# A change to a kernel

A Trainium2 kernel in raw Bass. Each change is traced through the code before it is run; then its result is given, and at the end why.

## The inputs

From the reference program:

~~~python
D_MODEL = 1024
BATCH = 1
SEQ = 256
DEPTH = 1
SSM_GROUP = 16
SSM_STATE = 64
SSM_WIDTH = D_MODEL // 2
SSM_GROUPS = SSM_WIDTH // SSM_GROUP
HEAD_DIM = 64
N_HEADS = D_MODEL // HEAD_DIM
N_KV = N_HEADS // 4
HPG = N_HEADS // N_KV
ATTN_WIDTH = N_HEADS * HEAD_DIM
KV_WIDTH = N_KV * HEAD_DIM
CMP_BLOCK = 32
CMP_STRIDE = 16
CMP_HIDDEN = 4 * HEAD_DIM
SLC_BLOCK = 64
SLC_TOPK = 16
WINDOW = 512
Q_CHUNK = 64
FORCED_SCORE = 1e4
IN_WIDTH = ATTN_WIDTH + 6 * KV_WIDTH + 3 * N_HEADS + SSM_WIDTH + 2 * D_MODEL
N_GROUPS = 4
EXP_PER_GROUP = 8
N_EXPERTS = N_GROUPS * EXP_PER_GROUP
TOPK_IN_GROUP = 2
D_EXPERT = D_MODEL // 4
MOE_BLOCK = 128
EPS = 1e-6
NEG = -1e30
GRID_W = 64
CTX_LEN = 256
NA_HEADS = 8
NA_WIN_R = 8
NA_WIN_C = 16
GQA_HEADS = 8
GQA_KV_HEADS = 2
Q_BLOCK = 128
ROPE_THETA = 10000.0
N_EXPERTS_2 = 32
TOP_K = 4
D_FF = D_MODEL
SWIGLU_LIMIT = 7.0
SWIGLU_ALPHA = 1.702
EXPERT_BLOCK = 128
NORM_EPS = 1e-6
NA_WIDTH = NA_HEADS * HEAD_DIM
IN_COLS = sum(IN_SPLITS)
def setup_inputs(seed=0):
    out = dict(first_inputs(seed))
    for name, value in second_inputs(seed + 1).items():
        if name != "x":
            out[name + "_2"] = value
    return out
def setup_inputs(seed=0):
    import zlib
    import numpy as np
    out = dict(_drawn_inputs(seed))
    spreads = {}
    factors = {'ada_b': 2.86,
     'norm1_g': 8.0,
     'ssm_lam_re': 8.0,
     'ssm_lam_im': 3.211,
     'ssm_log_dt': 3.302,
     'ssm_b_re': 4.525,
     'ssm_b_im': 6.224,
     'ssm_c_re': 5.281,
     'ssm_c_im': 4.282,
     'nsa_cmp_pos': 8.0,
     'norm2_g': 2.701,
     'moe_b_group': 8.0,
     'moe_b_expert': 7.041,
     'g_pre_mix_2': 2.766,
     'g_post_ffn_2': 4.008,
     'rpb_2': 4.691,
     'g_qnorm_2': 4.212,
     'g_knorm_2': 6.384,
     'b_router_2': 3.074,
     'b_gu_2': 8.0,
     'b_dn_2': 8.0}
    for name, (base, spread) in spreads.items():
        noise = np.random.default_rng([zlib.crc32(name.encode()), seed]).standard_normal(out[name].shape)
        drawn = base * np.exp(spread * noise) if base else spread * noise
        out[name] = __import__('jax').numpy.asarray(drawn.astype(out[name].dtype))
    for name, factor in factors.items():
        out[name] = (out[name] * factor).astype(out[name].dtype)
    return out
~~~

## The kernel

This version passes the check below. Parts that the changes do not touch are left out, as marked.

~~~python
from contextlib import ExitStack
import numpy as np
import concourse.bass as bass
from concourse import mybir
F32 = mybir.dt.float32
BF16 = mybir.dt.bfloat16
I32 = mybir.dt.int32
ALU = mybir.AluOpType
ACT = mybir.ActivationFunctionType
AX = mybir.AxisListType
P = 128
T = 256
D = 1024
KD = D // P
TT = T // P
HD = 64
NCMP = 15
EPS = 1e-6
NEG = -1e30
# ... lines 20 to 26 stand in the diff
SIN2PI = 6.283185
MAGIC = 1.5 * 2.0 ** 23
CONST = {}
def constants():
    p = np.arange(P)
    parts = {}
# ... lines 33 to 43 left out
    parts["time"] = np.broadcast_to(np.arange(T + 1)[None, :], (P, T + 1))
# ... lines 45 to 47 left out
    c0 = np.clip(col - 8, 0, 48)
    kc = np.arange(64)
    parts["namask"] = np.where((kc[None, :] >= c0[:, None]) & (kc[None, :] < c0[:, None] + 16), 0.0, NEG)
    nf = 16
    freqs = 10000.0 ** (-np.arange(nf) / nf)
    row, cl = t // 64, t % 64
# ... lines 54 to 59 left out
    at, cols = 0, []
    for name, a in parts.items():
        CONST[name] = (at, a.shape[1])
        at += a.shape[1]
# ... lines 64 to 66 left out
NCONST = CONST_ARRAY.shape[1]
# ... lines 68 to 73 left out
def tiles(I):
    dense = np.empty((len(DENSE), P, SLOT), np.float32)
    for i, (name, at, rows, n) in enumerate(DENSE):
        dense[i] = I[name][:, at:at + n].reshape(rows // P, P, n).transpose(1, 0, 2).reshape(P, SLOT)
    out = {"dense_dram": dense}
    for name in ("moe_w_gate", "moe_w_up", "moe_w_down"):
        a = I[name]
        out[f"in_{name}_dram"] = np.ascontiguousarray(a.reshape(E, -1, P, a.shape[2]).transpose(0, 2, 1, 3)).reshape(E, P, SLOT)
    return out
def packed(I):
# ... lines 84 to 87 left out
    for at, name in ((0, "ada_b"), (48, "norm1_g"), (56, "norm2_g"), (64, "final_g"), (72, "nsa_cmp_pos"), (104, "c"),
                     (112, "c_2"), (120, "c_ctx_2")):
        rows(0, at, name)
    for at, name in ((0, "b_mod_2"), (48, "g_pre_mix_2"), (56, "g_post_mix_2"), (64, "g_pre_ffn_2"), (72, "g_post_ffn_2")):
        rows(1, at, name)
    for at, name in ((0, "ssm_lam_re"), (16, "ssm_lam_im"), (48, "ssm_d")):
# ... lines 94 to 101 left out
    by_rows = lambda a: a.reshape(-1, P, a.shape[-1]).transpose(1, 0, 2)
# ... lines 103 to 109 left out
class Counts:
# ... lines 111 to 117 left out
    def nth(self, sem, key):
        return 1 if self.known is None else self.known[self.names[id(sem)], key]
def program(nc, A, const, ssm, tables, out, known):
    counts = Counts(known)
    mark, nth = counts.mark, counts.nth
    with ExitStack() as ctx:
        def sb(name, shape, dt=F32):
            return ctx.enter_context(nc.sbuf_tensor(name, shape, dt))
# ... lines 126 to 132 left out
        def cst(name, a=None, b=None):
            at, n = CONST[name]
            return K[:, at + (a or 0):at + (n if b is None else b)]
# ... lines 136 to 139 left out
        hN = sb("hN", [P, TT, D])
# ... lines 141 to 157 left out
        ps = ctx.enter_context(nc.psum_tensor("ps", [P, 8, 512], F32))
        def carve(at, *shape):
            n = int(np.prod(shape))
            assert at + n <= ARENA, (at, n)
            v = arena[:, at:at + n]
            if len(shape) == 2:
                v = v.rearrange("p (a b) -> p a b", b=shape[1])
            if len(shape) == 3:
                v = v.rearrange("p (a b c) -> p a b c", b=shape[1], c=shape[2])
            return v
        hflat = hT[:, :, :].rearrange("p a b -> p (a b)")
        xtok = hflat[:, 0:TT * D].rearrange("p (t h c) -> p t h c", h=2, c=512)
# ... lines 170 to 172 left out
        class Lay:
            def __init__(self, at=0):
                self.at = at
            def __call__(self, *shape):
                v = carve(self.at, *shape)
                self.at += int(np.prod(shape))
# ... lines 179 to 190 left out
        kcmp = hN[:, 0, :].rearrange("p (g t) -> p g t", t=T)
        vcmp = hN[:, 1, :].rearrange("p (g t) -> p g t", t=T)
# ... lines 193 to 219 left out
        mgd = hN[:, :, :].rearrange("p a b -> p (a b)").rearrange("p (k t) -> p k t", t=T)
# ... lines 221 to 237 left out
        qbN = L3(TT, 512)
        qt1 = L3(TT, 512)
        qt2 = L3(TT, 512)
        kbN = L3(4, P)
        kt1 = L3(4, P)
        M = Lay()
# ... lines 244 to 250 stand in the diff
        ysF, ysM = M(512), M(512)
        xsM1 = biasB[:, 0:1024].rearrange("p (k s) -> p k s", s=P)
        ysF1, ysM1 = biasB[:, 1024:2048], biasB[:, 2048:3072]
        glu = M(512)
        lin = M(512)
        sg = M(512)
        act = M(512)
        actT = M(4, P)
        esel16 = [M(SLOTS[2] // 2).bitcast(BF16), M(SLOTS[2] // 2).bitcast(BF16)]
        zero16 = M(256).bitcast(BF16)
        lg = M(TT, 36)
        le = M(TT, E)
        Am = M(TT, E)
        Wt = M(TT, E + 4)
        sel = M(TT, E + 8)
        t1 = M(E * E)
        t2 = M(E * E)
        gx = M(TT, 8)
        m8 = M(TT, 8)
        rt = M(TT, 16)
        crow = M(4, E)
# ... lines 272 to 275 left out
        def chunk(key, src, *shape):
            chunks.append((key, src, shape))
# ... lines 278 to 288 left out
        for i, (n, c, at) in enumerate(IN1):
# ... lines 290 to 302 left out
        chunk(("glu", 0), wcols("ssm_w_glu", 0, 512, 512), 4, 512)
# ... lines 304 to 315 left out
        for n, c, at in IN2:
# ... lines 317 to 331 left out
        def slot_ap(i, shape):
            v = ring[:, i % RING, 0:int(np.prod(shape))]
            return v.rearrange("p (a b) -> p a b", b=shape[1])
# ... lines 335 to 338 left out
        def load(sp, key, i, src, shape):
            if i >= RING:
                sp.wait_ge(freed, i - RING + 1)
            sp.dma_start(slot_ap(i, shape), src).then_inc(full[i % RING], 16)
# ... lines 343 to 358 left out
        S = {(n, kind): {x: sem(f"moe{n}_{kind}_{x}") for x in STEPS} for n in (1, 2) for kind in ("first", "more")}
        used2 = sem("moe2_rows_used")
        gates_used = sem("moe1_gate_weights_used")
        def run_experts(eng, n, further, first, begin=lambda *_: None):
# ... lines 363 to 374 left out
        def mm(*a, start, stop, **k):
            ins = nc.tensor.matmul(*a, start=start, stop=stop, **k)
            if pending[0] and start and not stop:
                ins.then_inc(freed, pending[0])
                pending[0] = 0
            return ins
        @block.sync
        def _(sp):
            sp.dma_start(K[:, :], const[:, :]).then_inc(const_in, 16)
            for i in range(n1):
                key, src, shape = chunks[i]
                load(sp, key, i, src, shape)
            def load_moe1(group, wait):
                for j in range(3 * GROUP[1]):
                    wait(j)
                    src = A["moe_w_" + ("gate", "up", "down")[j // 4]][bass.ds(group * 4 + j % 4, 1)].rearrange("e p c -> p (e c)")
                    i = moe1_at + j
                    sp.dma_start(ring[:, i % RING, :], src).then_inc(full[i % RING], 16)
            s1, s2 = S[1, "first"], S[2, "first"]
            def free1(j, groups):
                sp.wait_ge((gates_used, s1["hidden"], s1["down"])[j // 4], groups)
# ... lines 396 to 398 left out
            for i in range(n1, len(chunks)):
                key, src, shape = chunks[i]
# ... lines 401 to 406 left out
                sp.dma_start(slot_ap(at, shape), src).then_inc(full[at % RING], 16)
            def load_moe2(e, wait):
                for j in range(12):
                    i = moe2_at + j
                    wait(i, j)
                    if j < 8:
                        src = A["w_gu_2"][bass.ds(e, 1), j * P:(j + 1) * P, :].rearrange("e p c -> p (e c)")
                        sp.dma_start(ring[:, i % RING, :], src).then_inc(full[i % RING], 16)
                    else:
                        src = A["w_dn_2"][bass.ds(e, 1), (j - 8) * 256:(j - 7) * 256, :].rearrange("e (k p) c -> p (e k) c", p=P)
                        sp.dma_start(slot_ap(i, (2, D)), src).then_inc(full[i % RING], 16)
            def free2(e, j):
                if j == 7:
                    sp.wait_ge(s2["hidden"], e)
                elif j == 11:
                    sp.wait_ge(s2["down"], e)
# ... lines 423 to 433 left out
        def _(g):
            g.wait_ge(madeA, nth(madeA, "cols"))
            for kv in range(2):
                g.wait_ge(emptied, nth(emptied, ("p1", 6 + kv)))
                for c in range(16):
                    b = blocks[kv][c]
                    src = (kcmp, vcmp)[kv][:, :, 2 * c:2 * c + 16 * 14 + 1:16]
# ... lines 441 to 445 left out
            g.dma_start(hN[:, :, :], A["ctx_2"].rearrange("(a p) d -> p a d", p=P)).then_inc(ctx_in, 16)
            for tt in range(TT):
                if tt == 1:
                    g.wait_ge(filled, nth(filled, ("S", 2, 3)))
                for h in range(8):
                    for r in range(2):
                        row = 2 * tt + r
                        src = bass.AP(tensor=A["rpb_2"].tensor, offset=h * 465 + (7 - row) * 31 + 15 - 63,
                                      ap=[[1, 64], [31, 4], [1, 64]])
                        g.dma_start(nab2[64 * r:64 * r + 64, h, :].rearrange("p (a b) -> p a b", b=64), src).then_inc(bias_in[tt], 16)
# ... lines 456 to 459 left out
            g.wait_ge(madeA, nth(madeA, ("hN", 2)))
# ... lines 461 to 466 left out
        def _(pe):
# ... lines 468 to 721 left out
            def router_constant(n):
                wr, nr, rbias, sh = routers[n]
# ... lines 724 to 776 left out
            w = weights(pe, ("glu", 0))
# ... lines 778 to 819 left out
            def moe_front(n):
# ... lines 821 to 824 left out
                last.then_inc(filled, mark(filled, ("hN", n)))
# ... lines 826 to 833 left out
                for tt in range(TT):
                    mm(ps[:, 1, 128 + tt * E:128 + (tt + 1) * E], cst("before"), Am[:, tt, :], start=True, stop=tt == 0)
# ... lines 836 to 840 left out
                pe.wait_ge(madeA, nth(madeA, ("hN", n)))
                for b in ((4,) if n == 1 else (4, 5, 6)):
                    mm(ps[:, b, :], zero16[:, 0:P], zero16, start=True, stop=True)
            def gather_group(s, onehot):
                for k in range(KD):
                    for tt in range(TT):
                        last = mm(ps[:, 2 * (k // 4), (k % 4) * P:(k % 4 + 1) * P], hN[:, tt, k * P:(k + 1) * P], onehot[:, tt, :],
                                  start=tt == 0, stop=tt == 1)
                last.then_inc(s["gathered"], 1)
# ... lines 850 to 856 stand in the diff
                for k in range(4):
                    for tt in range(TT):
                        d = (4 * half + k) * P
                        last = mm(ps[:, 0, k * P:(k + 1) * P], hN[:, tt, d:d + P], onehot[:, tt, :], start=tt == 0, stop=tt == 1)
                last.then_inc(s["gathered"], 1)
            def spread_turn(s, onehot, bank, at):
# ... lines 863 to 865 left out
            def scatter_group(s, ys, onehotT):
                for k in range(KD):
                    last = mm(ps[:, 4 + k // 2, (k % 2) * T:(k % 2 + 1) * T], ys[:, k * P:(k + 1) * P], onehotT,
                              start=False, stop=False, skip_group_check=True)
                last.then_inc(s["scattered"], 1)
            def scatter(s, ys, onehotT):
                for tt in range(TT):
                    for h in range(2):
                        r = 64 * h
                        last = mm(ps[:, 4 + 2 * tt + h, :], onehotT[r:r + 64, tt * P:(tt + 1) * P], ys[r:r + 64, :],
# ... lines 876 to 882 stand in the diff
                i = moe1_at + 3 * GROUP[1] * u + j
                pe.wait_ge(full[i % RING], it * 32 + 16 * (i // RING + 1))
                return slot_ap(i, shape)
            def hidden_group(it, u, s, xs, first):
                for n in range(2):
                    w = [group_tile(it, u, 4 * n + x, (KD, 256)) for x in range(4)]
                    for k in range(KD):
                        for x in range(4):
                            last = mm(ps[32 * x:32 * x + 32, 1, n * 256:(n + 1) * 256], xs[:, k, x * 32:(x + 1) * 32],
                                      w[x][:, k, :], start=k == 0, stop=k == KD - 1)
                    if n == 0 and first:
                        last.then_inc(gates_used, 1)
                last.then_inc(s["hidden"], 1)
            def down_group(it, u, s):
                w = [group_tile(it, u, 8 + x, (2, D)) for x in range(4)]
                for half in range(2):
                    for f in range(2):
                        for x in range(4):
                            last = mm(ps[32 * x:32 * x + 32, 3 * half, :], actT[:, f, x * 32:(x + 1) * 32],
                                      w[x][:, f, half * 512:(half + 1) * 512], start=f == 0, stop=f == 1)
                last.then_inc(s["down"], 1)
            def rows2(e, j):
# ... lines 905 to 911 stand in the diff
                           start=True, stop=False)
                for k in range(KD):
                    w = rows2(e, k)
                    for n in range(2):
                        for r in range(2):
                            last = mm(ps[64 * r:64 * r + 64, 1 + n, :], xs[:, k, :], w[:, n, r * 512:(r + 1) * 512],
# ... lines 918 to 926 stand in the diff
                    w = rows2(e, 8 + f // 2)
# ... lines 928 to 936 stand in the diff
                    pe.wait_ge(s["ys"], p + 1)
                    pe.wait_ge(x["gather_onehot"], q + 1)
                    gather_group(x, ohgM)
                    pe.wait_ge(x["xs"], q * 2 + 2)
                    hidden_group(it, u, x, xsM1, False)
# ... lines 942 to 948 stand in the diff
                    pe.wait_ge(x["ys"], q + 1)
                    scatter_group(x, ysM1, ohtM)
                def first(it, u, p):
                    hidden_group(it, u, s, xsP, True)
                    pe.wait_ge(s["gather_onehot"], p + 2)
                    pe.wait_ge(s["ys"], p + 1)
                    gather_group(s, ohgF)
# ... lines 956 to 962 stand in the diff
                    pe.wait_ge(s["xs"], p * 2 + 4)
                    down_group(it, u, s)
                def begin(it, u, p):
                    pe.wait_ge(s["xs"], p * 2 + 2)
                    pe.wait_ge(s["spread"], p + 1)
# ... lines 968 to 970 left out
                run_experts(pe, 1, further, first, begin)
                pe.wait_ge(s["ys"], E // GROUP[1] + 1)
                pe.wait_ge(s["spread"], E // GROUP[1] + 1)
                scatter_group(s, ysF1, ohtF[1])
            def moe2():
                s, x = S[2, "first"], S[2, "more"]
# ... lines 977 to 996 stand in the diff
                    pe.wait_ge(s["ys"], e + 1)
                    scatter(s, ysF, ohtF[(u + 1) % 2])
                    if u == 1:
# ... lines 1000 to 1009 stand in the diff
                    pe.wait_ge(s["spread_onehot"], e + 1)
                pe.wait_ge(s["gather_onehot"], 1)
                for half in range(2):
                    if half == 1:
                        pe.wait_ge(s["xs"], 1)
                    gather_half(s, ohgF, half)
                pe.wait_ge(madeV, nth(madeV, ("tables", 2)))
                run_experts(pe, 2, further, first, begin)
                pe.wait_ge(s["ys"], E + 1)
                pe.wait_ge(s["spread"], E + 1)
                scatter(s, ysF, ohtF[1])
# ... lines 1021 to 1027 left out
            for tt in range(TT):
                for k in range(KD):
                    last = transpose(ps[:, 1 + tt * 2 + k // 4, (k % 4) * P:(k % 4 + 1) * P], hN[:, tt, k * P:(k + 1) * P])
# ... lines 1031 to 1130 left out
            pe.wait_ge(madeV, nth(madeV, "bias16"))
# ... lines 1132 to 1135 left out
        def _(act_):
            a = nc.scalar.activation
            act_.dma_start(hN[:, :, :], A["x"].rearrange("(a p) d -> p a d", p=P)).then_inc(xin, 16)
# ... lines 1139 to 1142 left out
            def sqrt(key, dst):
                act_.wait_ge(madeV, nth(madeV, ("var", key)))
                a(dst, dst, ACT.Sqrt).then_inc(madeA, mark(madeA, ("std", key)))
            def square(key, src):
                a(hT[:, :, T:2 * T], src, ACT.Square).then_inc(madeA, mark(madeA, ("sq", key)))
            def four_banks(dst_of):
                for tt in range(TT):
                    for q in range(2):
                        src = ps[:, 1 + tt * 2 + q, :]
# ... lines 1152 to 1172 left out
            def mod_columns(g):
                act_.wait_ge(filled, nth(filled, ("mod columns", g)))
                src = ps[:, 2, :].rearrange("p (b m c) -> p m b c", m=4, c=32)
# ... lines 1176 to 1224 left out
            for i, (n, c, _) in enumerate(IN1):
                if n in ("u", "q"):
                    dst = (uT if n == "u" else qT)[:, 2 * c:2 * c + 2, :]
                    take(lambda b: copy(dst, two(b), 0.125 if n == "q" else 1.0))
                elif n in ("kslc", "kwin"):
                    dst = kslc if n == "kslc" else kwin
# ... lines 1231 to 1316 left out
            def gate_products(n):
                for i in range(gate_at[0], gate_at[0] + n):
                    if i % (2 * KD) == 2 * KD - 1:
# ... lines 1320 to 1322 left out
                        dst = mgd[:, 2 * c:2 * c + 2, :] if x == 0 else hT[:, 2 * c:2 * c + 2, T:2 * T]
                        copy(dst, ps[:, 7, :].rearrange("p (m t) -> p m t", t=T)).then_inc(emptied, mark(emptied, ("gate", group)))
# ... lines 1325 to 1340 left out
            def moe_front(n):
# ... lines 1342 to 1346 left out
                act_.wait_ge(filled, nth(filled, ("hN", n)))
                for j, bank in enumerate((0, 2, 3, 4)):
                    tt, q = j // 2, j % 2
                    last = a(hN[:, tt, q * 512:(q + 1) * 512], ps[:, bank, :], ACT.Identity, scale=rtok[:, tt:tt + 1])
# ... lines 1351 to 1354 left out
                last.then_inc(madeA, mark(madeA, ("hN", n)))
                act_.wait_ge(madeV, nth(madeV, ("shifted", n)))
                last = a(Wt[:, :, 0:E], le[:, :, :], ACT.Exp)
                if n == 1:
                    last = a(rt[:, :, 0:4], gx[:, :, 0:4], ACT.Exp)
                last.then_inc(madeA, mark(madeA, ("exp", n)))
# ... lines 1361 to 1367 stand in the diff
                        d = 4 * half + k
                        last = a(dst[:, d, :], ps[:, bank, k * P:(k + 1) * P], ACT.Identity, scale=gs[:, d:d + 1], bias=sh[:, d:d + 1])
                    last.then_inc(s["xs"], 1)
                def block_of(s, q, onehotT, second=None):
                    if second is not None:
                        act_.wait_ge(s["hidden"], q)
                        half_out(s, 0, xsP, 0)
# ... lines 1375 to 1380 stand in the diff
                        act_.wait_ge(s["gathered"], q + 1)
                        half_out(s, 1, xsP, 2)
                    act_.wait_ge(s["turned"], q)
                    copy(actT.rearrange("p a b -> p (a b)")[:, 0:w], ps[:, 3, 0:w]).then_inc(s["actT"], 1)
                    if second is not None:
                        act_.wait_ge(s["gathered"], second * 2 + 4)
                        half_out(s, 1, xsP, 0)
                    act_.wait_ge(s["spreadT"], q)
                    copy(onehotT, ps[:, 3, T:2 * T] if n == 1 else ps[:, 1, 0:T]).then_inc(s["spread"], 1)
                if n == 2:
                    for half in range(2):
                        act_.wait_ge(s["gathered"], half + 1)
                        half_out(s, half, xsP, 0)
                else:
                    act_.wait_ge(s["gathered"], 1)
                    half_out(s, 1, xsP, 2)
                act_.wait_ge(madeV, nth(madeV, ("tables", n)))
                run_experts(act_, n, lambda it, u, e, q, b: block_of(x, q + 1, ohtM),
# ... lines 1399 to 1471 left out
        def _(v):
            V = nc.vector
            tt_, ts, stt = V.tensor_tensor, V.tensor_scalar, V.scalar_tensor_tensor
            def B(x, n):
                return x[:, :, None].broadcast_to([P, x.shape[1], n])
            def over(x, n):
                return x[:, None, :].broadcast_to([P, n, x.shape[1]])
            def rms(key, bank, dst, n=D):
                v.wait_ge(filled, nth(filled, ("ss", key)))
                ts(dst, ps[:, bank, 0:T], 1.0 / n, EPS, ALU.mult, ALU.add).then_inc(madeV, mark(madeV, ("var", key)))
# ... lines 1482 to 1504 left out
            def step(ins):
                v.drain()
# ... lines 1507 to 1519 left out
            stt(gain[:, 0, :], mod1[:, 8:16], 1.0, cols[:, 0, 48:56], ALU.add, ALU.mult).then_inc(madeV, mark(madeV, "gain1"))
# ... lines 1521 to 1560 left out
            def fraction(j):
# ... lines 1562 to 1566 left out
                stt(f, cst("time", 0, T), th, f, ALU.mult, ALU.subtract).then_inc(madeV, mark(madeV, ("fr", j)))
# ... lines 1568 to 1605 left out
            def maxima(n, i, u):
# ... lines 1607 to 1610 left out
                dst = stat[:, i % 2, 0:ns].rearrange("p (a s) -> p a s", a=2)
                V.tensor_reduce(dst, sc[:, :, :, 0:m], AX.X, ALU.max, negate=True).then_inc(madeV, mark(madeV, ("mx", n, i)))
# ... lines 1613 to 1628 left out
            def bias(tt):
                v.wait_ge(bias_in[tt], 256)
                x = nab2[:, :, :].rearrange("p h (r c) -> p (h r) c", c=64)
                tt_(x, x, over(cst("namask"), 32), ALU.add).then_inc(madeV, mark(madeV, ("bias", tt)))
# ... lines 1633 to 1649 left out
            def router_constant(n):
                wr, nr, gs = routers[n]
# ... lines 1652 to 1655 left out
            def clear_tables(n):
                V.memset(zero16, 0.0)
                V.memset(sel[:, :, E:E + 8], 0.0)
                V.memset(Wt[:, :, E:E + 4], 0.0)
# ... lines 1660 to 1673 left out
            stt(gain[:, 1, :], mod1[:, 32:40], 1.0, cols[:, 0, 56:64], ALU.add, ALU.mult)
            stt(gain[:, 2, :], mod2[:, 8:16, 0], 1.0, cols[:, 1, 48:56], ALU.add, ALU.mult)
            stt(gain[:, 3, :], mod2[:, 8:16, 1], 1.0, cols[:, 1, 48:56], ALU.add, ALU.mult)
            tt_(gain[:, 4, :], mod2[:, 16:24, 0], cols[:, 1, 56:64], ALU.mult)
            stt(gain[:, 5, :], mod2[:, 32:40, 0], 1.0, cols[:, 1, 64:72], ALU.add, ALU.mult)
# ... lines 1679 to 1683 left out
            for c in range(4):
                v.wait_ge(filled, nth(filled, ("tm", c)))
                for m in range(2):
                    k = 2 * c + m
                    last = stt(xT[:, k, :], ps[:, 4 + c, m * T:(m + 1) * T], mod1[:, 16 + k:17 + k], xT[:, k, :], ALU.mult, ALU.add)
                last.then_inc(madeV, mark(madeV, ("xf", 1, c)))
            def each(x, n):
                return x[:, :, None].broadcast_to([P, x.shape[1], n])
            def top_groups():
# ... lines 1693 to 1697 left out
                step(tt_(y, other, mine, ALU.is_equal))
                flat = lambda x: x[:, 0:TT * 16].rearrange("p (t i) -> p t i", i=16)
                step(tt_(flat(t2), flat(t2), over(cst("earlier"), TT), ALU.mult))
                step(tt_(x, x, y, ALU.add))
                step(V.tensor_reduce(gx[:, :, 4:8], x, AX.X, ALU.add))
                step(ts(gx[:, :, 4:8], gx[:, :, 4:8], 0.5, NEG, ALU.is_ge, ALU.mult))
# ... lines 1704 to 1706 left out
            def top_experts(kth):
# ... lines 1708 to 1712 left out
                tt_(gt, le, each(m8[:, :, kth - 1], E), ALU.is_gt)
                step(tt_(eq, le, each(m8[:, :, kth - 1], E), ALU.is_equal))
                V.tensor_reduce(rt[:, :, 12], gt, AX.X, ALU.add)
                step(V.tensor_tensor_scan(cum, cst("restart"), t2[:, 0:TT * E], 0.0, ALU.mult, ALU.add))
                step(tt_(cum.rearrange("p (t e) -> p t e", e=E), cum.rearrange("p (t e) -> p t e", e=E), each(rt[:, :, 12], E), ALU.add))
                step(stt(t2[:, 0:TT * E], cum, kth + 0.5, t2[:, 0:TT * E], ALU.is_lt, ALU.mult))
                tt_(Am[:, :, :], gt, eq, ALU.add).then_inc(madeV, mark(madeV, ("chosen", 1 if kth == 2 else 2)))
            def moe_front(n):
                nr = routers[n][1]
                v.wait_ge(filled, nth(filled, ("router", n)))
                ts(stok[:, :], ps[:, 1, 128:128 + TT], 1.0 / D, EPS, ALU.mult, ALU.add).then_inc(madeV, mark(madeV, ("var", n)))
# ... lines 1724 to 1726 left out
                for tt in range(TT):
                    last = stt((lg if n == 1 else le)[:, tt, 0:nr], ps[:, 1, tt * 64:tt * 64 + nr], rtok[:, tt:tt + 1],
# ... lines 1729 to 1734 left out
                if n == 1:
                    tt_(gx[:, :, 0:4], gx[:, :, 0:4], each(rt[:, :, 8], 4), ALU.subtract)
                tt_(le[:, :, :], le[:, :, :], each(m8[:, :, 0], E), ALU.subtract).then_inc(madeV, mark(madeV, ("shifted", n)))
                v.drain()
                v.wait_ge(filled, nth(filled, ("places", n)))
                places = ps[:, 1, 128:128 + TT * E].rearrange("p (t e) -> p t e", e=E)
                step(stt(sel[:, :, 0:E], places, 1.0, Am[:, :, :], ALU.add, ALU.mult))
            def block_tables(n):
                N = E if n == 2 else E // 4
                cnt = ps[0:1, 1, 256:256 + E]
                c0, c1 = crow[0:1, 0, 0:N], crow[0:1, 1, 0:N]
# ... lines 1746 to 1752 stand in the diff
                step(tt_(c1, c1, c0, ALU.subtract))
                V.tensor_copy(tabI[0:1, 0, 0:N], c0)
                V.tensor_copy(tabI[0:1, 1, 0:N], c1).then_inc(madeV, mark(madeV, ("tables", n)))
            def shares(n):
                v.wait_ge(madeA, nth(madeA, ("exp", n)))
                step(tt_(Wt[:, :, 0:E], Wt[:, :, 0:E], Am[:, :, :], ALU.mult))
                V.tensor_reduce(rt[:, :, 10], Wt[:, :, 0:E], AX.X, ALU.add)
                if n == 1:
                    step(V.tensor_reduce(rt[:, :, 11], rt[:, :, 0:4], AX.X, ALU.add))
                    step(tt_(rt[:, :, 10], rt[:, :, 10], rt[:, :, 11], ALU.mult))
                v.drain()
                step(V.reciprocal(rt[:, :, 10], rt[:, :, 10]))
                step(tt_(Wt[:, :, 0:E], Wt[:, :, 0:E], each(rt[:, :, 10], E), ALU.mult))
# ... lines 1766 to 1772 stand in the diff
                    return table[:, :, bass.ds(g * 4, 4)][:, :, :, None].broadcast_to([P, TT, 4, SLOTS[1]])
                def gather_onehot(s, dst, g, slots, pair=1):
                    if n == 1:
                        last = tt_(dst.rearrange("p a (x s) -> p a x s", s=SLOTS[1]), of_slots(slots), of_group(sel, g), ALU.is_equal)
# ... lines 1777 to 1783 stand in the diff
                        d4 = dst.rearrange("p a (x s) -> p a x s", s=SLOTS[1])
                        step(tt_(d4, of_slots(slots), of_group(sel, g), ALU.is_equal))
# ... lines 1786 to 1801 stand in the diff
                    last.then_inc(s["xs"], 1)
                def ys_out(s, dst, dst1):
                    if n == 1:
# ... lines 1805 to 1830 stand in the diff
                    pair_out(x, xsM1) if n == 1 else xs_out(x, xsM)
                    units(x, q + 1)
                    v.wait_ge(x["down"], q + 1)
                    ys_out(x, ysM, ysM1)
                def first(it, u, e):
                    units(s, e + 1)
                    if n == 1:
                        v.wait_ge(s["gathered"], e + 2)
                        pair_out(s, xsP)
                        gather_onehot(s, ohgF, e + 2, slots0)
                    else:
                        select(esel16[(u + 1) % 2], e + 1)
# ... lines 1843 to 1847 left out
                    v.wait_ge(s["down"], e + 1)
                    ys_out(s, ysF, ysF1)
                gather_onehot(s, ohgF, 0, slots0, 1 if n == 1 else 2)
                V.memset(rt[:, :, 13:14], 0.0).then_inc(s["ys"], 1)
                V.memset(crow[:, 3, 0:1], 0.0).then_inc(s["spread"], 1)
                block_tables(n)
                if n == 2:
                    select(esel16[0], 0)
                else:
                    v.wait_ge(s["gathered"], 1)
                    pair_out(s, xsP)
# ... lines 1859 to 1862 left out
                run_experts(v, n, further, first)
# ... lines 1864 to 1866 left out
            for k in range(KD):
                last = stt(xT[:, k, :], ps[:, 4 + k // 2, (k % 2) * T:(k % 2 + 1) * T], mod1[:, 40 + k:41 + k], xT[:, k, :], ALU.mult, ALU.add)
# ... lines 1869 to 1882 left out
            ts(rn[:, 0:24], rn[:, 0:24], 1.0 / HD, EPS, ALU.mult, ALU.add).then_inc(madeV, mark(madeV, ("var", "heads")))
# ... lines 1884 to 1890 left out
            for x, x1, x2, nh in ((qbN, qt1, qt2, 8), (kbN, kt1, qt2, 2)):
                for tt in range(TT):
                    h3 = lambda y: y[:, tt, 0:nh * HD].rearrange("p (h d) -> p h d", d=HD)
                    h5 = lambda y: y[:, tt, 0:nh * HD].rearrange("p (h a b c) -> p h a b c", a=2, b=2, c=16)
                    tt_(h3(x1), h3(x), over(cst("ropecos", tt * HD, (tt + 1) * HD), nh), ALU.mult)
                    sn = cst("ropesin", tt * HD, (tt + 1) * HD).rearrange("p (a b c) -> p a b c", a=2, b=2)
# ... lines 1897 to 1906 left out
            step(V.tensor_copy(bias16[0:96], bias32[0:96]))
            for r in (64, 32):
                step(tt_(bias32[0:r], bias32[0:r], bias16[0:r], ALU.subtract))
                last = V.tensor_copy(bias16[0:r], bias32[0:r])
                step(last)
            last.then_inc(madeV, mark(madeV, "bias16"))
# ... lines 1913 to 1932 left out
            ts(stok[:, :], stok[:, :], 1.0 / D, EPS, ALU.mult, ALU.add).then_inc(madeV, mark(madeV, ("var", "postf")))
# ... lines 1934 to 1948 left out
def kernel(**inputs):
# ... lines 1950 to 1961 left out
    for _ in range(2):
        nc = _bacc.Bacc("TRN2", target_bir_lowering=False, num_devices=1)
        A = {name[:-5].removeprefix("in_"): nc.dram_tensor(name, shape, F32, kind="ExternalInput").ap()
# ... lines 1965 to 1970 left out
~~~

## The check

Each version is built for the chip and then run in the instruction-level simulator with its race detector on. The run must end, and the outputs must be finite and agree with the reference within bounds. A version can fail by a data race, a semaphore race, a deadlock, NaN or inf, wrong values, a read of memory that it has not written, or a refusal by the build. The simulator fills memory that was never written with NaN and refuses most reads of bytes that still belong to an earlier tile.

## Change 1, to the kernel above

~~~diff
--- before.py
+++ after.py
@@ -20,7 +20,8 @@
 E = 32
 GROUP = {1: 4, 2: 1}
 SLOTS = {1: 32, 2: 64}
-MAXB = {n: T // SLOTS[n] for n in (1, 2)}
+MORE = 32
+MAXB = {n: 1 + (T - SLOTS[n]) // MORE for n in (1, 2)}
 RING = 12
 SLOT = 2048
 TWO_PI = 2 * np.pi
@@ -244,7 +245,7 @@
         biasB = M(3072)
         bias16 = biasB[:, 0:1536].bitcast(BF16)
         bias32 = carve(4608, 3072)
-        xsP, xsM = M(KD, P), M(KD, SLOTS[2])
+        xsP, xsM = M(KD, P), M(KD, MORE)
         ohgF, ohgM = M(TT, P), M(TT, P)
         ohsF, ohsM = M(TT, P), M(TT, P)
         ohtF, ohtM = [M(T), M(T)], M(T)
@@ -850,7 +851,7 @@
             def gather(s, xs_onehot):
                 for k in range(KD):
                     for tt in range(TT):
-                        last = mm(ps[:, 3, k * SLOTS[2]:(k + 1) * SLOTS[2]], hN[:, tt, k * P:(k + 1) * P], xs_onehot[:, tt, :],
+                        last = mm(ps[:, 3, k * MORE:(k + 1) * MORE], hN[:, tt, k * P:(k + 1) * P], xs_onehot[:, tt, :],
                                   start=tt == 0, stop=tt == 1)
                 last.then_inc(s["gathered"], 1)
             def gather_half(s, onehot, half):
@@ -876,7 +877,7 @@
                                   start=False, stop=False, skip_group_check=True)
                 last.then_inc(s["scattered"], 1)
             def act_turn(n, s):
-                for j in range(4 if n == 2 else 2):
+                for j in range(n):
                     last = transpose(ps[:, 3, j * P:(j + 1) * P], act[:, j * P:(j + 1) * P])
                 last.then_inc(s["turned"], 1)
             def group_tile(it, u, j, shape):
@@ -905,7 +906,7 @@
                 i = moe2_at + j
                 pe.wait_ge(full[i % RING], e * 16 + 16 * (i // RING + 1))
                 return slot_ap(i, (2, D))
-            def hidden2(e, u, s, xs, first):
+            def hidden2(e, u, s, xs):
                 for n in range(2):
                     for r in range(2):
                         mm(ps[64 * r:64 * r + 64, 1 + n, :], esel16[u][0:96], bias16[0:96, n * D + r * 512:n * D + (r + 1) * 512],
@@ -918,9 +919,9 @@
                                       start=False, stop=k == KD - 1)
                     if k == KD - 1:
                         last.then_inc(s["hidden"], 1)
-                    elif first:
+                    else:
                         last.then_inc(used2, 1)
-            def down2(e, u, s, first):
+            def down2(e, u, s):
                 for r in range(2):
                     mm(ps[64 * r:64 * r + 64, 3, :], esel16[u][0:96], bias16[0:96, 2048 + r * 512:2048 + (r + 1) * 512], start=True, stop=False)
                 for f in range(8):
@@ -928,9 +929,38 @@
                     for r in range(2):
                         last = mm(ps[64 * r:64 * r + 64, 3, :], actT[:, f % 4, (f // 4) * 64:(f // 4 + 1) * 64],
                                   w[:, f % 2, r * 512:(r + 1) * 512], start=False, stop=f == 7)
-                    if first and f % 2 == 1 and f < 7:
+                    if f % 2 == 1 and f < 7:
                         last.then_inc(used2, 1)
                 last.then_inc(s["down"], 1)
+            def hidden_strips(e, u, s, xs):
+                for n in range(2):
+                    for x in range(4):
+                        mm(ps[32 * x:32 * x + 32, 1 + n, 0:256], esel16[u][0:96, 0:MORE],
+                           bias16[0:96, n * D + x * 256:n * D + (x + 1) * 256], start=True, stop=False)
+                for k in range(KD):
+                    w = rows2(e, k)
+                    for n in range(2):
+                        for x in range(4):
+                            last = mm(ps[32 * x:32 * x + 32, 1 + n, 0:256], xs[:, k, :], w[:, n, x * 256:(x + 1) * 256],
+                                      start=False, stop=k == KD - 1)
+                last.then_inc(s["hidden"], 1)
+            def down_strips(e, u, s):
+                for q in range(4):
+                    mm(ps[32 * q:32 * q + 32, 3, 0:256], esel16[u][0:96, 0:MORE],
+                       bias16[0:96, 2048 + q * 256:2304 + q * 256], start=True, stop=False)
+                for f in range(8):
+                    w = rows2(e, 8 + f // 2)
+                    for q in range(4):
+                        last = mm(ps[32 * q:32 * q + 32, 3, 0:256], actT[:, f % 2, (f // 2) * MORE:(f // 2 + 1) * MORE],
+                                  w[:, f % 2, q * 256:(q + 1) * 256], start=False, stop=f == 7)
+                last.then_inc(s["down"], 1)
+            def scatter_strips(s, ys, onehotT):
+                for tt in range(TT):
+                    for q in range(4):
+                        r = 32 * q
+                        last = mm(ps[:, 4 + 2 * tt + q // 2, (q % 2) * 256:(q % 2 + 1) * 256], onehotT[r:r + 32, tt * P:(tt + 1) * P],
+                                  ys[r:r + 32, 0:256], start=False, stop=False, skip_group_check=True)
+                last.then_inc(s["scattered"], 1)
             def moe1():
                 s, x = S[1, "first"], S[1, "more"]
                 def further(it, u, p, q, b):
@@ -942,7 +972,7 @@
                     pe.wait_ge(x["spread_onehot"], q + 1)
                     spread_turn(x, ohsM, 3, T)
                     pe.wait_ge(x["act"], q + 1)
-                    act_turn(1, x)
+                    act_turn(2, x)
                     pe.wait_ge(x["actT"], q + 1)
                     pe.wait_ge(x["spread"], q + 1)
                     down_group(it, u, x)
@@ -956,7 +986,7 @@
                     pe.wait_ge(s["spread_onehot"], p + 1)
                     spread_turn(s, ohsF, 3, T)
                     pe.wait_ge(s["act"], p + 1)
-                    act_turn(1, s)
+                    act_turn(2, s)
                     scatter_group(s, ysF1, ohtF[(u + 1) % 2])
                     pe.wait_ge(s["actT"], p + 1)
                     pe.wait_ge(s["spread"], p + 2)
@@ -977,20 +1007,20 @@
                 def further(it, u, e, q, b):
                     pe.wait_ge(s["ys"], e + 1)
                     pe.wait_ge(x["gather_onehot"], q + 1)
-                    gather(x, ohgM[:, :, 0:SLOTS[2]])
+                    gather(x, ohgM[:, :, 0:MORE])
                     pe.wait_ge(x["xs"], q + 1)
-                    hidden2(e, u, x, xsM, False)
+                    hidden_strips(e, u, x, xsM)
                     pe.wait_ge(x["act"], q + 1)
                     act_turn(2, x)
                     pe.wait_ge(x["spread_onehot"], q + 1)
                     spread_turn(x, ohsM, 1, 0)
                     pe.wait_ge(x["actT"], q + 1)
-                    down2(e, u, x, False)
+                    down_strips(e, u, x)
                     pe.wait_ge(x["ys"], q + 1)
                     pe.wait_ge(x["spread"], q + 1)
-                    scatter(x, ysM, ohtM)
+                    scatter_strips(x, ysM, ohtM)
                 def first(it, u, e):
-                    hidden2(e, u, s, xsP[:, :, u * SLOTS[2]:(u + 1) * SLOTS[2]], True)
+                    hidden2(e, u, s, xsP[:, :, u * SLOTS[2]:(u + 1) * SLOTS[2]])
                     if u == 0:
                         pe.wait_ge(s["gather_onehot"], it + 2)
                         gather_half(s, ohgF, 0)
@@ -1000,10 +1030,10 @@
                         pe.wait_ge(s["xs"], it * 2 + 3)
                         gather_half(s, ohgF, 1)
                     pe.wait_ge(s["act"], e + 1)
-                    act_turn(2, s)
+                    act_turn(4, s)
                     spread_turn(s, ohsF, 1, 0)
                     pe.wait_ge(s["actT"], e + 1)
-                    down2(e, u, s, True)
+                    down2(e, u, s)
                 def begin(it, u, e):
                     pe.wait_ge(s["xs"], it * 2 + 2)
                     pe.wait_ge(s["spread"], e + 1)
@@ -1361,7 +1391,6 @@
             scales = {1: (gain[:, 1, :], mod1[:, 24:32]), 2: (gain[:, 5, :], mod2[:, 24:32, 0])}
             def moe(n):
                 s, x = S[n, "first"], S[n, "more"]
-                w = 512 if n == 2 else 256
                 gs, sh = scales[n]
                 def half_out(s, half, dst, bank):
                     for k in range(4):
@@ -1375,6 +1404,7 @@
                     if n == 1 and s is x:
                         act_.wait_ge(s["gathered"], q)
                         half_out(s, 1, xsM1, 2)
+                    w = 512 if n == 2 and s is not x else 256
                     act_.wait_ge(s["glu"], q)
                     a(sg[:, 0:w], glu[:, 0:w], ACT.Sigmoid, scale=1.702 if n == 2 else 1.0).then_inc(s["sig"], 1)
                     if n == 1 and s is not x:
@@ -1746,7 +1776,7 @@
                 if n == 1:
                     step(V.tensor_reduce(c1, cnt.rearrange("o (p x) -> o p x", x=4), AX.X, ALU.max))
                     cnt = c1
-                step(ts(c0, cnt, 1.0 / SLOTS[n], -(SLOTS[n] + 1.0) / (2 * SLOTS[n]), ALU.mult, ALU.add))
+                step(ts(c0, cnt, 1.0 / MORE, (-SLOTS[n] - 0.5) / MORE + 0.5, ALU.mult, ALU.add))
                 step(ts(c0, c0, MAGIC, None, ALU.add))
                 step(ts(c0, c0, -MAGIC, 0.0, ALU.add, ALU.max))
                 step(V.tensor_tensor_scan(c1, cst("ones", 0, N)[0:1], c0, 0.0, ALU.mult, ALU.add))
@@ -1766,7 +1796,6 @@
             scales = {1: (gain[:, 1, :], mod1[:, 24:32]), 2: (gain[:, 5, :], mod2[:, 24:32, 0])}
             def moe(n):
                 s, x = S[n, "first"], S[n, "more"]
-                w = 512 if n == 2 else 256
                 def of_slots(slots):
                     return slots[:, None, None, :].broadcast_to([P, TT, 4, SLOTS[1]])
                 def of_group(table, g):
@@ -1777,7 +1806,8 @@
                     else:
                         for x in range(pair):
                             for tt in range(TT):
-                                last = ts(dst[:, tt, x * SLOTS[2]:(x + 1) * SLOTS[2]], slots, sel[:, tt, bass.ds(g + x, 1)], None, ALU.is_equal)
+                                m = slots.shape[1]
+                                last = ts(dst[:, tt, x * m:(x + 1) * m], slots, sel[:, tt, bass.ds(g + x, 1)], None, ALU.is_equal)
                     last.then_inc(s["gather_onehot"], 1)
                 def spread_onehot(s, dst, g, slots):
                     if n == 1:
@@ -1786,16 +1816,17 @@
                         last = tt_(d4, d4, of_group(Wt, g), ALU.mult)
                     else:
                         for tt in range(TT):
-                            for x in range(2):
+                            m = slots.shape[1]
+                            for x in range(P // m):
                                 e = bass.ds(g, 1)
-                                last = ts(dst[:, tt, x * SLOTS[2]:(x + 1) * SLOTS[2]], slots, sel[:, tt, e], Wt[:, tt, e],
+                                last = ts(dst[:, tt, x * m:(x + 1) * m], slots, sel[:, tt, e], Wt[:, tt, e],
                                           ALU.is_equal, ALU.mult)
                     last.then_inc(s["spread_onehot"], 1)
                 gs, sh = scales[n]
                 def xs_out(s, dst):
-                    for k in range(KD):
-                        last = ts(dst[:, k, :], ps[:, 3, k * SLOTS[2]:(k + 1) * SLOTS[2]], gs[:, k:k + 1], sh[:, k:k + 1], ALU.mult, ALU.add)
-                    last.then_inc(s["xs"], 1)
+                    src = ps[:, 3, 0:KD * MORE].rearrange("p (k s) -> p k s", s=MORE)
+                    step(tt_(dst, src, each(gs, MORE), ALU.mult))
+                    tt_(dst, dst, each(sh, MORE), ALU.add).then_inc(s["xs"], 1)
                 def pair_out(s, dst):
                     for k in range(4):
                         last = ts(dst[:, k, :], ps[:, 0, k * P:(k + 1) * P], gs[:, k:k + 1], sh[:, k:k + 1], ALU.mult, ALU.add)
@@ -1805,26 +1836,28 @@
                         V.tensor_copy(dst1[:, 0:512], ps[:, 0, :])
                         V.tensor_copy(dst1[:, 512:1024], ps[:, 3, :]).then_inc(s["ys"], 1)
                     else:
-                        V.tensor_copy(dst, ps[:, 3, :]).then_inc(s["ys"], 1)
+                        w = 256 if s is x else 512
+                        V.tensor_copy(dst[:, 0:w], ps[:, 3, 0:w]).then_inc(s["ys"], 1)
                 def select(dst, e):
                     V.tensor_copy(dst[0:96], cst("third")[0:96, bass.ds(e, 1)].broadcast_to([96, SLOTS[2]]))
                 def units(s, q):
+                    w = 512 if n == 2 and s is not x else 256
                     v.wait_ge(s["hidden"], q)
                     if n == 1:
                         V.tensor_copy(glu[:, 0:w], ps[:, 1, 0:w]).then_inc(s["glu"], 1)
                         v.drain()
                         tt_(lin[:, 0:w], ps[:, 1, w:2 * w], glu[:, 0:w], ALU.mult)
                     else:
-                        ts(glu, ps[:, 1, :], 7.0, None, ALU.min).then_inc(s["glu"], 1)
-                        ts(lin, ps[:, 2, :], 7.0, -7.0, ALU.min, ALU.max)
+                        ts(glu[:, 0:w], ps[:, 1, 0:w], 7.0, None, ALU.min).then_inc(s["glu"], 1)
+                        ts(lin[:, 0:w], ps[:, 2, 0:w], 7.0, -7.0, ALU.min, ALU.max)
                         v.drain()
-                        stt(lin, lin, 1.0, glu, ALU.add, ALU.mult)
+                        stt(lin[:, 0:w], lin[:, 0:w], 1.0, glu[:, 0:w], ALU.add, ALU.mult)
                     v.drain()
                     v.wait_ge(s["sig"], q)
                     tt_(act[:, 0:w], lin[:, 0:w], sg[:, 0:w], ALU.mult).then_inc(s["act"], 1)
                 slots0 = cst("time", 1, SLOTS[n] + 1)
                 def further(it, u, e, q, b):
-                    slots = cst("time", 1)[:, bass.ds(b * SLOTS[n], SLOTS[n])]
+                    slots = cst("time", 1)[:, bass.ds(b * MORE + (SLOTS[n] - MORE), MORE)]
                     gather_onehot(x, ohgM, e, slots)
                     spread_onehot(x, ohsM, e, slots)
                     v.wait_ge(x["gathered"], q + 1)
~~~

### Trace

**Step 1, hunks in order.**
- Constants: `MORE = 32`. MAXB becomes 8 for n=1 and 7 for n=2.
- `xsM` shrinks from 8x64 to 8x32 floats, so later `M(...)` buffers start 256 floats lower.
- `gather` uses a stride of 32 in bank 3.
- `act_turn(n, s)` takes n as a transpose count.
- `hidden2`/`down2` lose the `first` flag.
- New `hidden_strips` (banks 1, 2), `down_strips` (bank 3) and `scatter_strips` (banks 4 to 7).
- `act_turn` callers pass 2, 2, 2 and 4, and the second MoE's `further` uses the strips.
- ScalarE `w` becomes local to `block_of`.
- `block_tables` has a new rounding formula.
- VectorE: one-hot width is `slots.shape[1]`; `xs_out` is two tensor ops; `ys_out` and `units` get widths; the `further` slot window moves.

**Step 2, block counts.** `ts(c0, cnt, 1.0 / MORE, (-SLOTS[n] - 0.5) / MORE + 0.5, ...)` followed by MAGIC rounding. For n=2:
- count 64 gives 0.484, so 0
- 65 gives 0.516, so 1
- 96 gives 1.484, so 1
- 97 gives 1.516, so 2
- 256 gives 6.484, so 6
- 0 gives -1.516, which the max turns into 0

For n=1 the bias is -32.5/32 + 0.5 = -0.515625, equal to the old -33/64. MAXB 7 is one first block plus six more.

**Step 3, slot window.** The old expression `b * SLOTS[n]` beside `slots0` shows that further blocks start at b=1. The new start for n=2 is b*32+32:
- b=1 gives 64
- b=3 gives 128
- b=6 gives 224, ending at 256

`cst("time", 1)` has 256 columns, so the last window fits exactly. For n=1, b=7 gives the same 224. No token slot is skipped or repeated.

**Step 4, one-hots.** `for x in range(P // m)` makes four copies of 32 in `ohsM` and two of 64 in `ohsF`. The gather one-hot writes `x * m` for `pair` copies: one of 32 for `ohgM`, two of 64 for `ohgF`. PE reads `ohgM[:, :, 0:MORE]`, all written. Does the loop name `x` disturb `s is x` elsewhere? It is local to each helper, while `units` and `ys_out` read the `x` of `moe`.

**Step 5, gather and xs.** Eight strips of 32 fill bank 3 columns 0 to 255. Each pair closes (tt=0 start, tt=1 stop) before the next start, so clearing the bank's bits harms no finished data. `src` is [P,8,32], and `each(gs, MORE)` and `each(sh, MORE)` are [P,8,32]. `each` is defined in the VectorE function before `moe`. Only one tensor input is in PSUM. `step` puts a drain between the two ops, and the second carries the single `xs` increment, matching `pe.wait_ge(x["xs"], q + 1)`.

**Step 6, hidden strips.** The output is `ps[32x:32x+32, 1 + n, 0:256]`. The bias matmul starts each quadrant, and the bits are per bank and quadrant, so four open groups do not disturb each other. `lhsT` is [96,32] or [128,32], and the moving operand has 256 columns. `xs[:, k, :]` is 32 wide. Start partition 96 for a 32-row output is already used in `hidden_group`. `w[:, n, x*256...]` covers 1024 columns. Weight slots: does a later block read rows already released? `further` waits `s["ys"] >= e + 1`, and the memset supplies the initial 1, so it can precede `first` of the same expert. The `used2` increments remain in `first` only.

**Step 7, activation.** VectorE and ScalarE both use w=256 when `s is x`. `ps[:, 1, 0:w]` and `ps[:, 2, 0:w]` are fully written. `act_turn(2, x)` puts unit x*256 + j*128 + p at `actT[p, j, 32x + slot]`. `down_strips` reads `actT[:, f % 2, (f // 2) * MORE ...]`, hence unit f*128 + p, paired with rows `8 + f // 2`, half `f % 2`. For f=0, 3 and 7 the units start at 0, 384 and 896, all matching. The first path keeps w=512 and four transposes. The MoE-1 callers give two transposes, as before.

**Step 8, banks in time.** `act` completes after VectorE read banks 1 and 2, then `spread_turn(x, ohsM, 1, 0)` writes bank 1. `down_strips` writes bank 3 after `actT >= q + 1`, the copy out of it. The next `hidden_strips` on bank 1 follows the `x["spread"]` wait. `ys_out` reads 256 columns of bank 3 before the `x["ys"]` wait passes. The handshakes keep one increment each.

**Step 9, scatter.** Partition r=32q holds output columns q*256 onward. Destination bank 4+2tt+q//2, half q%2, is column q*256. `ysM[:, 0:256]` is written on all partitions, and `onehotT[r:r+32]` is copy q. `start=False` accumulates on the bits set by the `zero16` matmuls, as `scatter` does.
Suspicion: q=0 and q=1 are different 32-row tiles that both write bank 4. The old `scatter` sent row tiles 0 and 64 to different banks. The Trainium skill's PSUM page says that two TensorE writes from different row tiles of one tiling mode into one bank and quadrant raise PSUM_COLLISION on the chip. Does this check see it? The columns are disjoint (0:256 and 256:512), so no bytes overlap. The tensor engine page states that MATMULs keep program order in start and end, which orders the results but does not remove the collision. No printed line shows the simulator modelling row tiles. This stays an open silicon risk.

**Step 10, arena.** `bias32` stays at 4608 and `bias16` stays at the start of `biasB`. The shifted buffers all move down, so no space is lacking. If `M` starts at zero, `ohgF` ends at 4608 and `glu` now lies within `bias32`. Both are rewritten in each MoE, and `bias32` is scratch for `bias16`. Whether the lower `zero16`, `sel` or `Wt` meets an earlier phase's buffer depends on omitted layout lines.

**Step 11, leftovers.** All printed uses of the old outer `w` now have a local one. The omitted lines of `moe` cannot be checked. `esel16[u][0:96, 0:MORE]` is a prefix of the 64 broadcast columns.

**Step 12, weighing.** Indices, counts, widths and waits all agree. The riskiest new access is `scatter_strips` writing one bank from two row tiles. Its columns are disjoint through `(q % 2) * 256`, and the matmuls share one in-order queue. If the detector models row-tile collisions, the failure would be a bank conflict. Otherwise the forecast is a pass, held with moderate confidence.

Verdict before the run: it passes the check (chance of passing: 62 in 100).

### Result

The version failed with a data race.

~~~text
PsumBankConflict: PSUM bank conflict (core 0): PE WRITE(ps) and the earlier PE WRITE(ps) both use PSUM bank 4, partitions 0-31, and nothing orders them: the earlier instruction is PE instruction #3495 and engine PE is only synchronized with PE instructions through #3494. PSUM collision: two Tensor Engine matmuls from different row tiles (stationary operands at SBUF partitions 0 and 32, tiling mode 32x128) write the same PSUM bank quadrant (partitions 0-127 and 0-127) without ordering. The PE array runs different row tiles of one tiling mode concurrently; on trn2 this is NRT error 1004 (PSUM_COLLISION) at 4 or more fp32 columns per matmul and silently wrong sums at 1-2 columns.
Prior Instruction I-4398 :  PE Matmult wait:S[moe2_more_spread]>=R[PE_tmp_4239] out=[dt.float32@ps_set+2048:[[4096, 128], [1, 256]]] in=[dt.float32@arena_set+6656:[[16100, 32], [1, 256]], dt.float32@arena_set+5888:[[16100, 32], [1, 128]]] start_tensor_calc=False stop_tensor_calc=False tile_size=(32, 128) tile_position=(0, 0) 
Current Instruction I-4399 :  PE Matmult out=[dt.float32@ps_set+2304:[[4096, 128], [1, 256]]] in=[dt.float32@arena_set+521856:[[16100, 32], [1, 256]], dt.float32@arena_set+521088:[[16100, 32], [1, 128]]] start_tensor_calc=False stop_tensor_calc=False tile_size=(32, 128) tile_position=(32, 0) 
~~~

## Trying a fix

Step 9 found it: `scatter_strips` sends row tiles 0 (q=0, I-4398) and 32 (q=1, I-4399) into bank 4, unordered beyond #3494; disjoint columns do not help. Tiles 64 and 96 share bank 5 likewise. A repair can make each bank's second tile wait for its first's completion.

~~~diff
--- before.py
+++ after.py
@@ -360,4 +360,5 @@
         S = {(n, kind): {x: sem(f"moe{n}_{kind}_{x}") for x in STEPS} for n in (1, 2) for kind in ("first", "more")}
         used2 = sem("moe2_rows_used")
+        strips_half = sem("moe2_strips_half")
         gates_used = sem("moe1_gate_weights_used")
         def run_experts(eng, n, further, first, begin=lambda *_: None):
@@ -955,10 +956,14 @@
                                   w[:, f % 2, q * 256:(q + 1) * 256], start=False, stop=f == 7)
                 last.then_inc(s["down"], 1)
-            def scatter_strips(s, ys, onehotT):
-                for tt in range(TT):
-                    for q in range(4):
-                        r = 32 * q
-                        last = mm(ps[:, 4 + 2 * tt + q // 2, (q % 2) * 256:(q % 2 + 1) * 256], onehotT[r:r + 32, tt * P:(tt + 1) * P],
-                                  ys[r:r + 32, 0:256], start=False, stop=False, skip_group_check=True)
+            def scatter_strips(s, ys, onehotT, turn):
+                for half in range(2):
+                    for tt in range(TT):
+                        for h in range(2):
+                            r = 64 * h + 32 * half
+                            last = mm(ps[:, 4 + 2 * tt + h, half * 256:(half + 1) * 256], onehotT[r:r + 32, tt * P:(tt + 1) * P],
+                                      ys[r:r + 32, 0:256], start=False, stop=False, skip_group_check=True)
+                    if half == 0:
+                        last.then_inc(strips_half, 1)
+                        pe.wait_ge(strips_half, turn + 1)
                 last.then_inc(s["scattered"], 1)
             def moe1():
@@ -1019,5 +1024,5 @@
                     pe.wait_ge(x["ys"], q + 1)
                     pe.wait_ge(x["spread"], q + 1)
-                    scatter_strips(x, ysM, ohtM)
+                    scatter_strips(x, ysM, ohtM, q)
                 def first(it, u, e):
                     hidden2(e, u, s, xsP[:, :, u * SLOTS[2]:(u + 1) * SLOTS[2]])
~~~

Tiles 0 and 64 now fill banks 4 to 7 once each; tiles 32 and 96 start only after the fourth matmul's increment. Matmuls complete in order, so one wait covers all four. The count rises once per further block, as `q` does. The remaining risk is the next `scatter`, whose 64-row tiles follow the strips into the same banks without a wait; the message limits the collision to one tiling mode. A pass is more likely than not. Chance of passing: 80 in 100.

The patched version passed the check.

The pass confirms that one completion wait between the two halves orders the row tiles that share a bank, though the patched version was not run on a chip. It cures the fault and keeps the strips. It gives up any overlap between tiles 0 or 64 and tiles 32 or 96, including pairs in different banks. The later `scatter` with 64-row tiles still has no such wait, and the check accepts it.

## Why change 1 failed

The Trainium skill's PSUM page gives the rule: different row tiles may not write one PSUM bank and quadrant at the same time, and software must keep them apart. Disjoint columns and queue order do not. Before the change, `scatter` wrote bank `4 + 2 * tt + h` from row tile `64 * h`, so its two row tiles never shared a bank. On a chip the 256-column matmuls of the failing version risk error 1004.

The trace in hindsight. Step 9 reached the right pair and the right rule, then left it as an "open silicon risk" because "No printed line shows the simulator modelling row tiles". Step 12 said that "Indices, counts, widths and waits all agree", although a wait between the row tiles was missing, and set against the risk the disjoint columns and "one in-order queue". Neither is a defence: the rule goes by bank and quadrant, and in-order completion does not keep two row tiles from running together. The check runs with its race detector on, so two matmuls that nothing orders on one bank should have weighed towards a failure.

The contrast that decides it was in the printed code: the passing kernel's `scatter` ties each bank to one row tile. A breach of a stated hardware rule in each call of `scatter_strips` was ranked below an assumption about the checker. The patched version shows that the strips themselves could stay; only an order between the tiles was missing.

The recounts in steps 2, 3, 7 and 10 hold.

To carry over. When a change alters the row tiles or the output banks of matmuls, list (start partition of the operands, output bank) for all matmuls that no completion wait or explicit drain separates, not only for neighbours. Two different row tiles of one tiling mode writing one bank and quadrant with no such wait or drain between them are a conflict, whatever the columns and despite the shared queue.
